# A change to a kernel

A Trainium2 kernel in raw Bass. Each change is traced through the code before it is run; then its result is given, and at the end why.

## The inputs

From the reference program:

~~~python
D_MODEL = 1024
BATCH = 1
SEQ = 256
DEPTH = 1
DEC_BATCH = 8
DEC_SEQ = 4
PAST_LEN = 2048
PAGE_SIZE = 128
D_MIX = D_MODEL
W_RWKV = D_MIX // 2
N_R = 64
H_R = W_RWKV // N_R
LORA_W = D_MODEL // 16
LORA_A = D_MODEL // 16
LORA_G = D_MODEL // 8
R_PROJ = 3 * W_RWKV + LORA_W + LORA_A + LORA_G
GN_EPS = 64e-5
W_GDN = D_MIX - W_RWKV
D_G = 128
H_G = W_GDN // D_G
GDN_CONV_DIM = 3 * W_GDN
CONV_W = 4
G_PROJ = GDN_CONV_DIM + W_GDN + 2 * H_G
P_TOT = R_PROJ + G_PROJ
GDN_CHUNK = 64
N_MEM = 256
H_X = 4
D_X = D_MODEL // H_X
N_EXPERTS = 32
TOP_K = 4
D_FF = D_MODEL
SWIGLU_LIMIT = 7.0
SWIGLU_ALPHA = 1.702
MOE_BLOCK = 128
RMS_EPS = 1e-6
kernel_name = 'hymba_rwkv7_gdn_memx_moe_step'
F32 = jnp.float32
~~~

The reference program's inputs, by name, type and shape:

~~~text
x_prompt: float32 [1, 256, 1024]
x_sample: float32 [8, 4, 1024]
mem_prompt: float32 [1, 256, 1024]
state_rwkv: float32 [1, 8, 8, 64, 64]
state_rwkv_shift: float32 [1, 8, 1792]
state_gdn: float32 [1, 8, 4, 128, 128]
state_gdn_conv: float32 [1, 8, 3, 1536]
cache_mem_k: float32 [1, 8, 256, 4, 256]
cache_mem_v: float32 [1, 8, 256, 4, 256]
norm_mix: float32 [1, 1024]
w_in: float32 [1, 1024, 3848]
mu_shift: float32 [1, 1792]
w0: float32 [1, 512]
w2_decay: float32 [1, 64, 512]
a0: float32 [1, 512]
a2_iclr: float32 [1, 64, 512]
g2_gate: float32 [1, 128, 512]
k_k: float32 [1, 512]
k_a: float32 [1, 512]
r_k: float32 [1, 8, 64]
lnx_w: float32 [1, 512]
lnx_b: float32 [1, 512]
conv_w: float32 [1, 4, 1536]
a_log: float32 [1, 4]
dt_bias: float32 [1, 4]
gdn_norm_w: float32 [1, 128]
w_out: float32 [1, 1024, 1024]
norm_cross: float32 [1, 1024]
norm_mem: float32 [1, 1024]
wq_x: float32 [1, 1024, 1024]
wk_x: float32 [1, 1024, 1024]
wv_x: float32 [1, 1024, 1024]
wo_x: float32 [1, 1024, 1024]
norm_ffn: float32 [1, 1024]
router_w: float32 [1, 1024, 32]
router_b: float32 [1, 32]
w1_e: float32 [1, 32, 1024, 2048]
b1_e: float32 [1, 32, 2048]
w2_e: float32 [1, 32, 1024, 1024]
b2_e: float32 [1, 32, 1024]
final_norm: float32 [1024]
~~~

## The kernel

This version passes the check below. Parts that the changes do not touch are left out, as marked.

~~~python
from contextlib import ExitStack
import concourse.bass as bass
from concourse import mybir
F32 = mybir.dt.float32
I32 = mybir.dt.int32
ALU = mybir.AluOpType
ACT = mybir.ActivationFunctionType
AXX = mybir.AxisListType.X
P = 128
D = 1024
KC = D // P
TP, NB, TS = 256, 8, 4
# ... lines 13 to 16 left out
HG, DG = 4, 128
# ... lines 18 to 30 left out
HX, DX = 4, 256
NE, TOPK = 32, 4
RMS_EPS = 1e-6
GN_EPS = 64e-5
LIMIT, ALPHA = 7.0, 1.702
# ... lines 36 to 65 left out
        def sb(st, name, shape, dt=F32, side="left"):
            return st.enter_context(nc.sbuf_tensor(name, shape, dt, side=side))
        ps = outer.enter_context(nc.psum_tensor("ps", [P, 8, 512], F32))
        ident = sb(outer, "ident", [P, P])
# ... lines 70 to 82 left out
class Ahead:
# ... lines 84 to 91 left out
    def half(self, sp, dst, name, done, j):
        v = self.a[name][0].rearrange("(c p) n -> p c n", c=KC)
        cols = slice(512 * j, 512 * j + 512)
        sp.dma_start(dst[:, :, cols], v[:, :, cols]).then_inc(done[j], 16)
# ... lines 96 to 98 left out
    def whole(self, sp, dst, name, done):
        sp.dma_start(dst[:, :, :], self.a[name][0].rearrange("(p c) n -> p c n", c=KC)).then_inc(done, 16)
    def more(self):
        self.wb = self.sb(self.outer, "wb", [P, KC, D], side="right")
    def experts(self):
        self.wc, self.wd = (self.sb(self.outer, n, [P, HK, 2 * D], side="right") for n in ("wc1", "wd1"))
# ... lines 105 to 108 left out
        self.w1_d = w1_view(self.a)
        self.w2_d = self.a["w2_e"][0].rearrange("e (h p c) n -> h p e c n", h=2, c=HK)
    def first_experts(self, sp):
        a = self.a
        sp.dma_start(self.rw, a["router_w"][0].rearrange("(p c) e -> p c e", c=KC)).then_inc(self.rt_in, 16)
        sp.dma_start(self.gfx, a["norm_ffn"][0].rearrange("(h p c) -> p h c", h=2, c=HK)).then_inc(self.rt_in, 16)
        sp.dma_start(self.rb, a["router_b"][0].partition_broadcast(P)).then_inc(self.rt_in, 16)
        load_w1(sp, a, self, 1)
        for h in range(2):
            sp.dma_start(self.w2[:, h].unsqueeze(1), self.w2_d[h][:, 0:1]).then_inc(self.w2_in[h], 16)
        for h, w in enumerate((self.wc, self.wd)):
            sp.dma_start(w[:, :, :].unsqueeze(1), self.w1_d[h][:, 1:2]).then_inc(self.w1_in1[h], 16)
# ... lines 121 to 186 left out
S_BE, S_G, S_GC, S_NEG, S_EG, S_KT, S_GL, S_X, S_Y, S_U, S_DT, S_AL = range(12)
WC = CW - 1 + TP + NB * (CW - 1 + TS)
# ... lines 189 to 209 left out
def front(nc, a, out, sb, ps, ident, ones, x, g8, eps, m):
    with ExitStack() as st:
# ... lines 212 to 242 left out
        with ExitStack() as s0:
            h_tm = sb(s0, "h_tm", [P, 3, D])
            x_sq, x_root, x_h, x_turned = (sem(n) for n in ("x_sq", "x_root", "x_h", "x_turned"))
            x_chain = Count(sem("x_chain"))
            with nc.Block() as block:
# ... lines 248 to 274 left out
                def _(act):
                    act.wait_ge(masks.sem, 1)
                    nc.scalar.activation(stat[:, 0, 3:4], eps[:, 0:1], ACT.Sqrt)
                    for i, (_, n) in enumerate(TILES):
# ... lines 279 to 282 left out
                        nc.scalar.activation(stat[:n, i, 1:2], stat[:n, i, 0:1], ACT.Sqrt, bias=eps[:n, 0:1],
                                             scale=1.0 / D).then_inc(x_root, 1)
# ... lines 285 to 325 left out
        th = [rw3[:, j * HG * WC:(j + 1) * HG * WC].rearrange("p (i w) -> p i w", i=HG) for j in range(2)]
# ... lines 327 to 334 left out
        th_ready, z_done, z_t, wl_ready = (sem(n) for n in ("th", "z", "z_t", "wl"))
# ... lines 336 to 346 left out
        with nc.Block() as block:
# ... lines 348 to 597 left out
            def _(act):
                def empty(t):
# ... lines 600 to 602 left out
                    if q.kind == "r":
# ... lines 604 to 609 left out
                        nc.scalar.copy(last[:, q.i, :], src[:, TP - 1::TS]).then_inc(ev, 1)
                    elif q.kind == "ba":
                        nc.scalar.copy(ba[:, :], src).then_inc(ev, 1)
# ... lines 613 to 622 left out
                    else:
                        nc.scalar.activation(m.zt[:, q.i, :], src, ACT.Copy, scale=0.5).then_inc(ev, 1)
                def exps(p):
# ... lines 626 to 628 left out
                    for dst, j, s in ((px, 0, 1.0), (pc, 1, 1.0), (pi, 1, -1.0)):
                        nc.scalar.activation(dst[:, p, 0:TP].rearrange("p (i t) -> p i t", i=2), v[:, :, j, :],
                                             ACT.Exp, scale=s).then_inc(p_ready, 1)
                act.wait_ge(turned_ok, 3)
                for t in range(len(seq)):
                    empty(t)
                    if t == 2:
                        act.wait_ge(mixed, 2)
                        nc.scalar.activation(thx[0:64, :], xm[0:64, 12, :], ACT.Tanh).then_inc(th_ready, 1)
                        nc.scalar.activation(sg[:, :], xm[:, 13, :], ACT.Tanh, scale=0.5).then_inc(th_ready, 1)
# ... lines 639 to 643 left out
                    elif t == 4:
                        for i, (_, n) in enumerate(TILES):
                            act.wait_ge(z_done, i + 1)
                            nc.scalar.activation(wl[:n, i, :], ps[:n, 3 + i, :], ACT.Tanh, scale=0.5).then_inc(z_t, 1)
                    elif t == 6:
                        act.wait_ge(sq_ready, 1)
                        for p in pairs:
                            act.wait_ge(a_done, p + 1)
                            nc.scalar.activation(av[:, p, :], ps[:, p, 0:T], ACT.Tanh, bias=rkc[:, p:p + 1],
                                                 scale=0.5).then_inc(a_t, 1)
                    elif t == 8:
# ... lines 655 to 658 left out
                        for i in range(2):
                            nc.scalar.activation(stat[:, i, 1:2], stat[:, i, 0:1], ACT.Sqrt, bias=eps[:, 0:1],
                                                 scale=1.0 / D).then_inc(mem_root, 1)
                    elif t == 10:
                        for p in pairs:
                            act.wait_ge(g_done, p + 1)
                            nc.scalar.copy(m.gate[:, p, :], ps[:, 2 + p, 0:T]).then_inc(gate_ok, 1)
# ... lines 666 to 668 left out
                    elif t == 14:
                        act.wait_ge(cs_done, 5)
                        v = ps[:, 4, 0:256].rearrange("p (q j t) -> p q j t", q=4, j=2)
                        for dst, j, s in ((px, 0, 1.0), (pc, 1, 1.0), (pi, 1, -1.0)):
                            nc.scalar.activation(dst[:, :, TP:], v[:, :, j, :], ACT.Exp, scale=s).then_inc(p_ready, 1)
# ... lines 674 to 680 left out
                    elif t == 16:
# ... lines 682 to 684 left out
                        nc.scalar.activation(sc[:, S_U, :], sc[:, S_Y, :], ACT.Exp, scale=-1.0).then_inc(ex, 1)
                        act.wait_ge(ex, 1)
                        nc.scalar.activation(sc[:, S_U, :], sc[:, S_U, :], ACT.Ln, bias=1.0).then_inc(ln, 1)
                    elif t in (18, 19):
                        act.wait_ge(mem_t, t - 17)
                        for c in range(4 * (t - 18), 4 * (t - 18) + 4):
                            at = NM * (c % 2)
                            ins = nc.scalar.activation(m.hTm[:, c, :], ps[:, 1 + c % 4 // 2, at:at + NM], ACT.Copy,
                                                       scale=g8[:, 2, c:c + 1])
# ... lines 694 to 705 left out
                    elif t == 21:
                        act.wait_ge(convd, 2)
                        nc.scalar.activation(th[0][:, :, 0:WV], cv[:, k_t, 0:WV], ACT.Tanh).then_inc(th_v, 1)
                    elif t == 22:
                        act.wait_ge(sq, 1)
                        nc.scalar.activation(th[0][:, :, 0:WV], cv[:, k_t, 0:WV], ACT.Square).then_inc(sqd, 1)
                    elif t == 23:
                        act.wait_ge(convd, 4)
                        nc.scalar.activation(th[1][:, :, 0:WV], cv[:, q_t, 0:WV], ACT.Tanh).then_inc(th_v, 1)
# ... lines 715 to 717 left out
                    elif t == 25:
                        act.wait_ge(sq, 2)
                        nc.scalar.activation(th[1][:, :, 0:WV], cv[:, q_t, 0:WV], ACT.Square).then_inc(sqd, 1)
# ... lines 721 to 723 left out
                    elif t == 28:
                        act.wait_ge(convd, 6)
                        nc.scalar.activation(th[0][:, :, 0:WV], cv[:, v_t, 0:WV], ACT.Tanh).then_inc(th_v, 1)
                act.wait_ge(ev, len(seq))
                nc.scalar.activation(thz, m.zt[:, :, :], ACT.Tanh).then_inc(zth, 1)
# ... lines 729 to 733 left out
            def _(dve):
# ... lines 735 to 901 left out
                nc.vector.tensor_tensor(sc[:, S_KT, :], sc[:, S_GL, :], sc[:, S_GC, :], ALU.subtract).then_inc(gm_ok, 1)
# ... lines 903 to 929 left out
def invert(nc, sb, ps, ident, m, name, flats, mb, gmx, tinv, tinvg):
    with ExitStack() as st:
# ... lines 932 to 955 left out
        with nc.Block() as block:
# ... lines 957 to 970 left out
            def _(dve):
# ... lines 972 to 974 left out
                nc.vector.tensor_tensor(tr[2], over(m.id64[:, :], U), tr[2], ALU.subtract).then_inc(init, 1)
                nc.vector.memset(tinvg[high, :, low], 0.0)
                dve.wait_ge(init, 1)
                for lv, g in steps:
                    dve.wait_ge(z_done[g], lv)
                    nc.vector.tensor_tensor(tr[g], tr[g], out_of(("Z", lv, g)), ALU.subtract).then_inc(z_ok[g], 1)
# ... lines 981 to 986 left out
            def _(act):
                nc.scalar.copy(gd[low], gmx[low, :, 0, low]).then_inc(gd_ok, 1)
                nc.scalar.copy(gd[high], gmx[high, :, 0, high]).then_inc(gd_ok, 1)
                act.wait_ge(m.state_out, 16 * PAIRS)
                for kind, lv, g in order:
                    if kind == "T":
                        act.wait_ge(t_done[g], lv)
                        nc.scalar.copy(tt[g], out_of((kind, lv, g))).then_inc(t_ok[g], 1)
                    if kind == "X":
                        act.wait_ge(x_done[g], lv)
                        nc.scalar.copy(xt[g], out_of((kind, lv, g))).then_inc(x_ok[g], 1)
                act.wait_ge(n_done, 1)
                nc.scalar.copy(tt[2][low], blocks(ps[:, n_bank, :])[low]).then_inc(n_ok, 1)
                act.wait_ge(p_done, 1)
                nc.scalar.copy(xt[2][high], blocks(ps[:, p_bank, :])[high]).then_inc(p_ok, 1)
            @block.tensor
            def _(pe):
# ... lines 1004 to 1007 left out
                for i, (kind, lv, g) in enumerate(order):
# ... lines 1009 to 1024 left out
                    dst = out_of((kind, lv, g))
# ... lines 1026 to 1035 left out
class MemoryKV:
    NW = 2
    def __init__(self, nc, a, a_out, sb, st, sem, ident, ps, hTm, kT, vtm):
        self.nc, self.ident, self.ps, self.hTm, self.kT, self.vtm = nc, ident, ps, hTm, kT, vtm
# ... lines 1040 to 1080 left out
    def take(self, act, kind, j):
# ... lines 1082 to 1084 left out
        else:
            if kind == "k" and j >= 2:
                act.wait_ge(self.stored[j % 2], 16 * (j // 2))
            dst = self.k_tm[:, j % 2] if kind == "k" else self.vtm[:, :, DX * j:DX * j + DX]
            ins = self.nc.scalar.copy(dst, self.ps[:, 6, :].rearrange("p (i n) -> p i n", i=2))
        ins.then_inc(self.kept, 1)
def sample_step(nc, a, out, sb, ps, ident, ones, m):
    with ExitStack() as st:
# ... lines 1093 to 1129 left out
        with nc.Block() as block:
# ... lines 1131 to 1276 left out
            def _(dve):
# ... lines 1278 to 1300 left out
                nc.vector.tensor_tensor(tinv[:, :, :], over(ident[:], 3), tinv[:, :, :], ALU.subtract).then_inc(in_ok, 1)
# ... lines 1302 to 1313 left out
                nc.vector.tensor_tensor(tinv[:, :, :], tinv[:, :, :],
                                        ps[:, 7, 0:3 * P].rearrange("p (u t) -> p u t", u=3), ALU.subtract).then_inc(z_ok, 1)
# ... lines 1316 to 1364 left out
            def _(act):
# ... lines 1366 to 1368 left out
                nc.scalar.copy(stt[:, :, :].rearrange("p u t -> p (u t)"), ps[:, 7, 0:3 * P]).then_inc(t_ok, 1)
                kv.take(act, "k", 0)
                act.wait_ge(x_done, 1)
                nc.scalar.copy(sxt[:, :, :].rearrange("p u t -> p (u t)"), ps[:, 3, 0:3 * P]).then_inc(x_ok, 1)
                for p, b in ((1, 1), (3, 5)):
                    act.wait_ge(turned, p + 1)
                    nc.scalar.copy(mst[:, p].rearrange("p b v -> p (b v)"), ps[:, b, :]).then_inc(kept[1], 1)
# ... lines 1376 to 1378 left out
                nc.scalar.activation(zg1[:, :], ps[:, 5, 0:DG], ACT.Copy, scale=m.sc[:, S_EG, 8:9]).then_inc(zg_ok, 1)
                kv.take(act, "turn", 1)
                kv.take(act, "k", 2)
                for h in range(2, HG):
                    for e in range(NB):
                        ins = nc.scalar.activation(sst[:, h, e, :], sst[:, h, e, :], ACT.Copy,
                                                   scale=m.glb[:, NB * h + e:NB * h + e + 1])
# ... lines 1386 to 1389 left out
def prompt_chunks(nc, out, sb, ps, ident, ones, m):
    with ExitStack() as st:
# ... lines 1392 to 1406 left out
        with ExitStack() as s1:
# ... lines 1408 to 1419 left out
            with nc.Block() as block:
# ... lines 1421 to 1476 left out
                def _(dve):
                    for q in by_dve:
# ... lines 1479 to 1498 left out
                        else:
                            u = PAIRS * q[1]
                            dst = mb if q[0] == "mb" else mk
# ... lines 1502 to 1510 left out
                def _(act):
                    def turn(q):
                        act.wait_ge(pe_done, order.index(q) + 1)
                        b = ps[:, bank[q], :]
                        for h in range(HG):
                            u = 4 * q[1] + h
                            if q[0] == "kt":
                                ins = nc.scalar.activation(kt[:, u, :], b[:, P * h:P * h + P], ACT.Copy,
                                                           scale=m.sc[:, S_KT, u:u + 1])
                            elif q[0] == "vt":
                                ins = nc.scalar.copy(vt[:, u, :], b[:, P * h:P * h + P])
                        if q[0] in ("bt", "at"):
                            dst = be_tm if q[0] == "bt" else ka_tm
# ... lines 1524 to 1550 left out
        with nc.Block() as block:
# ... lines 1552 to 1622 left out
            def _(act):
                for c in range(NCR):
                    i = c // 2
                    act.wait_ge(r_done, c + 1)
                    nc.scalar.copy(flat(rr[:, :, :]), ps[:, 0, 0:256]).then_inc(r_ok, 1)
                    if c == 2:
                        act.wait_ge(ks_done, 2)
                        for h in range(HG):
                            ins = nc.scalar.activation(qs[:, h, :], ps[:, 5, P * h:P * h + P], ACT.Copy,
                                                       scale=m.sc[:, S_EG, 4 + h:5 + h])
                        ins.then_inc(qs_ok, 1)
                    if c == 1:
                        act.wait_ge(o_done, 1)
                        nc.scalar.copy(flat(m.y_g[:, 0:4, :]), ps[:, 7, :]).then_inc(o_ok, 1)
                    act.wait_ge(y_done, c + 1)
                    nc.scalar.copy(flat(m.y_r[:, PAIRS * c:PAIRS * c + PAIRS, :]), ps[:, 2, 0:256]).then_inc(y_ok, 1)
# ... lines 1639 to 1679 left out
def read_out(nc, out, sb, ps, ident, eps, m, ahead):
    with ExitStack() as st:
# ... lines 1682 to 1691 left out
        with nc.Block() as block:
# ... lines 1693 to 1707 left out
            def _(act):
                act.wait_ge(v_ok, 1)
                nc.scalar.activation(mom[:, 2, :], mom[:, 1, :], ACT.Sqrt, bias=eps[:, 1:2], scale=1.0 / NR).then_inc(
                    root, 1)
                act.wait_ge(v_ok, 2)
                nc.scalar.activation(mom[:, 3, 0:9], mom[:, 3, 0:9], ACT.Sqrt, bias=eps[:, 0:1],
                                     scale=1.0 / DG).then_inc(root, 1)
# ... lines 1715 to 1785 left out
def project_add(nc, sb, ps, ident, x, yT, wt, w_in, name, load):
    with ExitStack() as st:
# ... lines 1788 to 1791 left out
        with nc.Block() as block:
# ... lines 1793 to 1820 left out
            def _(act):
                act.wait_ge(summed, 4)
                nc.scalar.copy(part[:, :], ps[:, 4, 0:DX]).then_inc(part_ok, 1)
# ... lines 1824 to 1832 left out
def attention(nc, a, out, ahead, sb, ps, ident, ones, x, g8, stat, eps, kT, vtm):
    with ExitStack() as st:
        sem = semaphores(nc, st, "at")
        oT = sb(st, "oT", [P, KC, T])
        with ExitStack() as s0:
# ... lines 1838 to 1845 left out
            with ExitStack() as s1:
# ... lines 1847 to 1850 left out
                with nc.Block() as block:
# ... lines 1852 to 1884 left out
                    def _(act):
                        for c in range(1, KC, 2):
                            act.wait_ge(turned, c + 1)
                            nc.scalar.activation(hT[:, c, :], ps[:, c % 4, 0:T], ACT.Copy,
                                                 scale=g8[:, 1, c:c + 1]).then_inc(kept[1], 1)
# ... lines 1890 to 1896 left out
                        nc.scalar.activation(rstd[:, 2:3], ps[:, 7, 0:1], ACT.Sqrt, bias=eps[:, 0:1],
                                             scale=1.0 / D).then_inc(root_ok, 1)
                        act.wait_ge(sq_ok, 3)
                        nc.scalar.activation(rstd[:, 0:2], stat[:, 0:2, 0], ACT.Sqrt, bias=eps[:, 0:1],
                                             scale=1.0 / D).then_inc(root_ok, 1)
# ... lines 1902 to 1916 left out
def attend(nc, sb, ps, ident, qT, kT, v, oT, rstd, hT, qm, cache):
    with ExitStack() as st:
# ... lines 1919 to 1934 left out
        with nc.Block() as block:
# ... lines 1936 to 2085 left out
            def _(act):
# ... lines 2087 to 2104 left out
                for h in range(HX):
                    act.wait_ge(o_done, h + 1)
                    nc.scalar.copy(oT[:, 2 * h:2 * h + 2, 0:TP], ps[:, out_bank[h], :].rearrange("p (c t) -> p c t", c=2))
                act.wait_ge(so_done, 1)
                nc.scalar.copy(os_[:, :], ps[:, 2, 0:DX]).then_inc(so_ok, 1)
class Cache:
    def __init__(self, nc, a, sb, st, wb):
# ... lines 2112 to 2114 left out
        self.slot_in = [sem(f"in{j}") for j in range(9)]
        self.kd = a["cache_mem_k"][0].rearrange("b (i p) h d -> b p i (h d)", p=P)
        self.vd = a["cache_mem_v"][0].rearrange("b (i p) h d -> b p i (h d)", p=P)
    def load_k(self, sp, b):
        sp.dma_start(self.slots[b], self.kd[b]).then_inc(self.slot_in[b], 16)
    def load_v(self, sp, b):
        j = (NB + b) % 9
        sp.dma_start(self.slots[j], self.vd[b]).then_inc(self.slot_in[j], 16)
    def k_at(self, b):
        return self.slots[b], (self.slot_in[b], 16)
    def v_at(self, b):
        j = (NB + b) % 9
        return self.slots[j], (self.slot_in[j], 32 if b else 16)
CAP = 64
HK = 4
NQ = P
LIST = 2 * NE
def w1_view(a):
    return a["w1_e"][0].rearrange("e (h p c) n -> h p e c n", h=2, c=HK)
def load_w1(sp, a, ahead, h):
    w = (ahead.wa, ahead.wb)[h]
    sp.dma_start(w[:, :, :].rearrange("p (c g) n -> p c (g n)", g=2).unsqueeze(1),
                 w1_view(a)[h][:, 0:1]).then_inc(ahead.w1_in[h], 16)
def experts(nc, a, out, ahead, sb, ps, ident, ones, x, g8, stat, eps):
    with ExitStack() as st:
        sem = semaphores(nc, st, "mo")
        w2, w1_d, w2_d = ahead.w2, ahead.w1_d, ahead.w2_d
        w1 = [[w[:, :, :].rearrange("p (c g) n -> p c (g n)", g=2) for w in (ahead.wa, ahead.wb)],
              [w[:, :, :] for w in (ahead.wc, ahead.wd)]]
        w1_in, w2_in = [ahead.w1_in, ahead.w1_in1], ahead.w2_in
        gfx, big = ahead.gfx, ahead.big
        h_tm = sb(st, "eh_tm", [P, 2, D])
        code = big[:, 3976:3976 + 3 * NE].rearrange("p (i e) -> p i e", i=3)
        gate = sb(st, "gate_e", [P, 3, NE])
        tab = sb(st, "tab", [1, LIST + 2], I32)
        base, iota = big[:, 3848:3912], big[:, 3912:3976]
        pick = sb(st, "pick", [P, 2, CAP])
# ... lines 2152 to 2157 stand in the diff
        gsel = sb(st, "gsel", [P, 3, 2, CAP])
        gT = sb(st, "gT", [P, 3, P])
        off = sb(st, "off", [P, 3])
        offs = sb(st, "offs", [P, 3, 4])
        y = sb(st, "y", [P, 512])
        slots = [w.rearrange("p c n -> p (c n)") for w in (w1[0] + [w2[:, :, :, :].rearrange("p h c n -> p (h c) n")] + w1[1])]
        slot_in = [*ahead.w1_in, w2_in[0], *ahead.w1_in1]
        half_in = [sem(f"half_in{u}") for u in range(2)] + [w2_in[1]] + [sem(f"half_in{u}") for u in range(3, 5)]
        b1_in = [sem(f"b1_in{s}") for s in range(2)]
        w1_half, w2_half = sem("w1_half"), sem("w2_half")
        w1_done, cmb_done, gath_done, gt_done, at_done, w2_done = (
            sem(n) for n in ("w1_done", "cmb_done", "gath_done", "gt_done", "at_done", "w2_done"))
        th_ok, at_ok, y_ok = (sem(n) for n in ("th_ok", "at_ok", "y_ok"))
        hg_ok, act_ok, add_ok, sel_ok, xT_ok, g_ok, gt_ok, glu_ok, off_ok, offs_ok = (
            sem(n) for n in ("hg_ok", "act_ok", "add_ok", "sel_ok", "xT_ok", "g_ok", "gt_ok", "glu_ok", "off_ok",
                             "offs_ok"))
        b1_d = a["b1_e"][0].rearrange("e (g r n) -> g r e n", g=2, n=512)
        def load_b1(sp, e, s):
            for g in range(2):
                sp.dma_start(b1[CAP * g:CAP * g + 2, s].unsqueeze(1), b1_d[g][:, e]).then_inc(b1_in[s], 16)
        fy = [h_tm[:, 0, :], h_tm[:, 1, :], w1[1][1][:, 1, 0:D]]
# ... lines 2179 to 2185 left out
        def as_w1(u):
            return slots[u % 5].rearrange("p (c n) -> p c n", c=HK)
        def as_w2(u):
            return slots[u % 5].rearrange("p (h c n) -> p h c n", h=2, c=HK)
        def landed(more, u):
            first = sum(1 for v in range(5, u + 1) if v % 5 == u % 5)
            second = sum(1 for v in range(5, u + 1) if v % 5 == u % 5 and v % 3 == 2)
            if u % 5 == 2:
                return 128 * more + 144 + 16 * first, 128 * more + 144 + 16 * second
            return 64 * more + 80 + 16 * first, 16 * second
# ... lines 2196 to 2214 left out
        def take_x(dst, c, b):
            nc.vector.tensor_tensor(dst, ps[:, b:b + 2, 0:4 * CAP].rearrange("p h (e t) -> p h e t", e=4),
                                    over(over(gfx[:, :, c], 4, 2), CAP, 3), ALU.mult).then_inc(xT_ok, 1)
# ... lines 2218 to 2229 left out
        with ExitStack() as rt:
# ... lines 2231 to 2265 left out
            with nc.Block() as block:
                @block.sync
                def _(sp):
# ... lines 2269 to 2271 left out
                    for s in range(2):
                        load_b1(sp, slice(s, s + 1), s)
                    load_w1(sp, a, ahead, 0)
                    def expert(k):
                        if isinstance(k, int):
                            return slice(k, k + 1)
                        return bass.ds(sp.value_load(tab[0:1, bass.ds(k, 1)], min_val=0, max_val=NE - 1), 1)
                    def next_w1(k, s):
                        e = expert(k + 2)
                        for h in range(2):
                            sp.wait_ge((w1_half, w1_done)[h], k + 1)
                            sp.dma_start(w1[s % 2][h].unsqueeze(1), w1_d[h][:, e]).then_inc(w1_in[s % 2][h], 16)
                            if h == 0:
                                load_b1(sp, e, s % 2)
                    def next_w2(k):
                        e = expert(k + 1)
                        for h in range(2):
                            sp.wait_ge((w2_half, w2_done)[h], k + 1)
                            sp.dma_start(w2[:, h].unsqueeze(1), w2_d[h][:, e]).then_inc(w2_in[h], 16)
                    for s in range(8):
                        next_w1(s, s)
                        next_w2(s)
                    sp.wait_ge(tab_ok, 1)
                    more = extra_rounds(sp)
                    with sp.Fori(0, more) as j:
# ... lines 2297 to 2317 stand in the diff
                        dst = (out[1].rearrange("b t d -> (b t) d") if i == 2 else
                               out[0][0].rearrange("(i p) d -> i p d", p=P)[i])
                        sp.dma_start(dst, fy[i][:TILES[i][1], :]).then_inc(stored, 16)
                    sp.wait_ge(stored, 48)
                @block.gpsimd
                def _(pool):
# ... lines 2324 to 2331 left out
                    step(nc.gpsimd.iota(iota[:, :], [[1, CAP]], 0, 0, allow_small_or_imprecise_dtypes=True))
                    step(nc.gpsimd.iota(lists[:, 0, :], [[-NE, 4]], 0, 1, allow_small_or_imprecise_dtypes=True))
                    step(nc.gpsimd.memset(gT[:, :, :], 0.0))
                    nc.gpsimd.memset(base[:, 0:NE], 1.0).then_inc(placed, 1)
                    zero_dead(nc, st)
                @block.tensor
                def _(pe):
# ... lines 2339 to 2344 left out
                    def logits(c):
# ... lines 2346 to 2349 left out
                        return nc.tensor.matmul(ps[:NE, 4, 0:T], rw[:, c, :], hT[:, c, :], start=(c == 0),
                                                stop=(c == KC - 1))
                    def turn_logits():
                        pe.wait_ge(lgT_ok, 1)
                        for i, (t0, n) in enumerate(TILES[:2]):
                            nc.tensor.matmul(ps[:n, 5 + i, 0:NE], lgT[:, t0:t0 + n], ident[:NE, :NE], start=True, stop=True)
                        for j, r in enumerate(quarter):
                            ins = nc.tensor.matmul(ps[r, 7, NE:2 * NE], lgT[:, TP:T], ident[:NE, :NE], start=True,
                                                   stop=True, tile_position=(0, NS * j))
                        ins.then_inc(lg_turned, 1)
                    def combine(i, b):
                        if i == 2:
                            for j in (0, 2, 1, 3):
                                r = slice(CAP * (j // 2), CAP * (j // 2) + CAP)
                                ins = nc.tensor.matmul(ps[NS * j:NS * j + NS, b, 0:DX], gT[r, 2, NS * j:NS * j + NS],
                                                       y[r, DX * (j % 2):DX * (j % 2) + DX], start=True, stop=True,
                                                       tile_position=(CAP * (j // 2), NS * j))
                        else:
                            for half in range(2):
# ... lines 2369 to 2375 stand in the diff
                            wu, wd = w1[s % 2], w2
                            w1_ok = [(sem, 64 * j + 16 * p + 16) for sem in w1_in[s % 2]]
                            w2_ok = [(sem, 16 * k + 16) for sem in w2_in]
                        else:
                            wu, wd = [as_w1(u), as_w1(u + 1)], as_w2(u + 2)
                            w1_ok = [(slot_in[(u + h) % 5], landed(j, u + h)[0]) for h in range(2)]
                            w2_ok = [((slot_in, half_in)[h][(u + 2) % 5], landed(j, u + 2)[h]) for h in range(2)]
# ... lines 2383 to 2388 left out
                        for g in range(2):
                            r = slice(CAP * g, CAP * g + 2)
                            for half in range(2):
                                ins = nc.tensor.matmul(ps[CAP * half:CAP * half + CAP, g, :], pick[r, half, :],
                                                       b1[r, s % 2, :], start=True, stop=False)
                        for h in range(2):
                            pe.wait_ge(*w1_ok[h])
                            for c in range(HK):
                                for g in range(2):
                                    for half in range(2):
                                        c0 = D * g + 512 * half
                                        ins = nc.tensor.matmul(ps[CAP * half:CAP * half + CAP, g, :], xe[:, h, c, :],
                                                               wu[h][:, c, c0:c0 + 512], start=False,
                                                               stop=(h == 1 and c == HK - 1))
                            if h == 0:
                                ins.then_inc(w1_half, 1)
                            if h == 0 and first:
                                pe.wait_ge(hit_ok, 1)
# ... lines 2407 to 2412 stand in the diff
                            pe.wait_ge(tab_ok, 1)
                        combine(0, 6)
                        if more_x:
                            pe.wait_ge(sel_ok, 2 * j + 2 * o + s // 4 + 2)
                            pe.wait_ge(xT_ok, k + 4)
# ... lines 2418 to 2427 stand in the diff
                            ins = nc.tensor.transpose(ps[:, 1, P * i:P * i + P], gsel[:, i].rearrange("p r t -> p (r t)"),
# ... lines 2429 to 2445 stand in the diff
                    for c in range(KC):
                        ins = logits(c)
                        if c + 3 < KC:
                            turn(c + 3)
                        if c == 2:
                            pe.wait_ge(rep_ok, 1)
# ... lines 2452 to 2462 left out
                    for i in range(3):
                        for j in range(i):
                            nc.tensor.matmul(ps[:, i, 0:NE], ones[:, :], mask[:, j, :], start=(j == 0), stop=False)
                        lhs, n = (stri4.rearrange("p j t -> p (j t)"), NS) if i == 2 else (stri, P)
                        ins = nc.tensor.matmul(ps[:, i, 0:NE], lhs, mask[:n, i, :], start=(i == 0), stop=True)
# ... lines 2468 to 2479 left out
                    for j in range(3):
                        for half in range(2):
                            ins = nc.tensor.matmul(ps[sides[half], 7, P * j:P * j + P], gate[:, j, :], ident[:], start=True,
                                                   stop=True, tile_position=(0, CAP * half))
# ... lines 2484 to 2490 left out
                        counted, 1)
                    for s in range(8):
                        item(0, 0, s, True)
                    pe.wait_ge(tab_ok, 1)
                    more = extra_rounds(pe)
# ... lines 2496 to 2503 stand in the diff
                    pe.wait_ge(add_ok, 3 * n)
                    for i in (0, 2, 1):
                        combine(i, last_bank[i])
                    pe.wait_ge(xs_ok, 1)
                    for j in range(4):
# ... lines 2509 to 2512 left out
                def _(act):
                    def keep(c):
                        act.wait_ge(turned, c + 1)
                        nc.scalar.activation(hT[:, c, :], ps[:, c % 4, 0:T], ACT.Copy,
                                             scale=g8[:, 3, c:c + 1]).then_inc(kept[1], 1)
                    def square(i):
                        n = TILES[i][1]
                        nc.scalar.activation(h_tm[:n, i % 2, :], x[:n, i, :], ACT.Square,
# ... lines 2521 to 2529 left out
                    nc.scalar.activation(rstd[:, 2:3], ps[:, 7, 0:1], ACT.Sqrt, bias=eps[:, 0:1],
                                         scale=1.0 / D).then_inc(root_ok, 1)
                    for i in range(2):
                        nc.scalar.activation(rstd[:, i:i + 1], stat[:, i, 0:1], ACT.Sqrt, bias=eps[:, 0:1],
                                             scale=1.0 / D).then_inc(root_ok, 1)
                    keep(7)
                    act.wait_ge(inv_ok, 1)
                    for i in range(2):
                        nc.scalar.activation(h_tm[:, i, :].rearrange("t (h c p) -> t h c p", h=2, c=HK),
                                             x[:, i, :].rearrange("t (h p c) -> t h c p", h=2, c=HK), ACT.Copy,
                                             scale=rstd[:, i:i + 1]).then_inc(h_ok, 1)
                    act.wait_ge(spread, 1)
                    nc.scalar.activation(hs, ps[:, 5, 0:DX].rearrange("p (m c) -> p c m", c=HK), ACT.Copy,
                                         scale=rstd[:, 2:3]).then_inc(h_ok, 1)
                    nc.scalar.copy(xs, ps[:, 5, 0:DX])
                    act.wait_ge(shifted, 2)
                    nc.scalar.activation(top[:, :, 4:8], top[:, :, 4:8], ACT.Exp).then_inc(ex, 1)
                    act.wait_ge(masked, 1)
                    nc.scalar.copy(mrep, over(mask, 4, 2)).then_inc(m_ok, 1)
                    act.wait_ge(g_turned, 1)
# ... lines 2550 to 2569 stand in the diff
                        if i == 2:
                            act.wait_ge(back, 1)
                        else:
                            act.wait_ge(added, i + 1)
                        nc.scalar.activation(fy[i][:n, :], whole[i], ACT.Square, accum_out=stat[:n, i, 0:1]).then_inc(
                            squared, 1)
                        act.wait_ge(squared, at + 1)
                        nc.scalar.activation(stat[:n, i, 1:2], stat[:n, i, 0:1], ACT.Sqrt, bias=eps[:n, 0:1],
                                             scale=1.0 / D).then_inc(rooted, 1)
                @block.vector
                def _(dve):
                    def add(i, b, done=None):
                        v, w = ((xs, ps[:, b, 0:DX]) if i == 2 else
                                (x[:, i, :].rearrange("p (h d) -> p h d", h=2), ps[:, b:b + 2, :]))
                        nc.vector.tensor_tensor(v, v, w, ALU.add).then_inc(add_ok if done is None else done, 1)
                    def listed_at(k):
                        if isinstance(k, int):
                            return slice(k, k + 1)
                        return bass.ds(dve.value_load(tab[0:1, bass.ds(k, 1)], min_val=0, max_val=NE - 1), 1)
                    def codes(e):
# ... lines 2590 to 2596 stand in the diff
                        nc.vector.tensor_scalar(hl[:, :], ps[:, 1, :], LIMIT, -LIMIT, ALU.min, ALU.max)
                        if more_x:
                            dve.wait_ge(cmb_done, 3 * k + 1)
                            add(0, 6)
                        dve.wait_ge(th_ok, k + 1)
                        nc.vector.scalar_tensor_tensor(hg[:, :], th[:, :], 1.0, hg[:, :], ALU.add, ALU.mult).then_inc(
                            glu_ok, 1)
                        dve.wait_ge(glu_ok, k + 1)
                        nc.vector.scalar_tensor_tensor(hl[:, :], hl[:, :], 1.0, hg[:, :], ALU.add, ALU.mult).then_inc(
                            act_ok, 1)
                        if not more_x:
                            dve.wait_ge(cmb_done, 3 * k + 1)
                            add(0, 6)
                        dve.wait_ge(cmb_done, 3 * k + 2)
                        add(1, 6 if more_x else 3)
                        dve.wait_ge(cmb_done, 3 * k + 3)
                        add(2, 0)
                        dve.wait_ge(gt_done, k + 1)
                        nc.vector.tensor_copy(gT[:, :, :].rearrange("p i t -> p (i t)"), ps[:, 1, 0:3 * P]).then_inc(
                            gt_ok, 1)
                        if more_x:
                            dve.wait_ge(gath_done, k + 5)
                            take_x(new_x(s), s % 4, 3)
                        if more_x or s < 7:
                            e = listed_at(k + 1)
                            nc.vector.tensor_scalar(off[:, :], codes(e), base_of(k + 1), None,
                                                    ALU.subtract).then_inc(off_ok, 1)
                            dve.wait_ge(off_ok, k + 2)
                            weigh(e)
                        if more_x:
                            nc.vector.tensor_scalar(offs[:, :, s % 4], codes(listed_at(k + 8)), base_of(k + 8), None,
                                                    ALU.subtract).then_inc(offs_ok, 1)
                        if more_x and s % 4 == 3:
                            dve.wait_ge(offs_ok, k + 1)
                            select()
                    for half in range(2):
                        r = slice(CAP * half, CAP * half + CAP)
                        nc.vector.tensor_copy(pick[r, :, :], over(ident[r, CAP * half:CAP * half + 2], CAP, 2))
# ... lines 2635 to 2645 left out
                    nc.vector.tensor_copy(lgT, ps[:NE, 4, 0:T]).then_inc(lgT_ok, 1)
# ... lines 2647 to 2659 left out
                    d.step(dve, nc.vector.tensor_tensor(one, over(over(iota[:, 0:NE], TOPK), 3),
                                                        over(idf[:, :, 0:TOPK], NE, 3), ALU.is_equal))
                    nc.vector.tensor_tensor(top[:, :, 4:8], top[:, :, 0:4], over(top[:, :, 0], 4, 2),
                                            ALU.subtract).then_inc(shifted, 1)
# ... lines 2664 to 2668 left out
                    d.step(dve, nc.vector.scalar_tensor_tensor(q[:, Q_E:Q_E + 1], q[:, Q_OFF:Q_OFF + 1], -float(NE),
                                                               lists[:, 0, 0:1], ALU.mult, ALU.add))
                    nc.vector.tensor_scalar(q[:, Q_OFF:Q_OFF + 1], q[:, Q_OFF:Q_OFF + 1], float(CAP), None, ALU.mult)
                    d.step(dve, nc.vector.tensor_scalar(q[:, Q_E:Q_E + 1], q[:, Q_E:Q_E + 1], float(NE), None, ALU.add))
                    dve.wait_ge(ranked, 1)
                    d.step(dve, nc.vector.scalar_tensor_tensor(code[:, :, :], ps[:, 0:3, 0:NE], 1.0, mask, ALU.add,
                                                               ALU.mult))
                    nc.vector.tensor_scalar(off[:, :], code[:, :, 0], 1.0, None, ALU.subtract).then_inc(off_ok, 1)
                    d.step(dve, nc.vector.tensor_scalar(offs[:, :, :], code[:, :, 0:4], 1.0, None, ALU.subtract))
# ... lines 2678 to 2683 left out
                    d.step(dve, nc.vector.tensor_tensor(one, one, over(top[:, :, 4:8], NE, 3), ALU.mult))
# ... lines 2685 to 2692 left out
                    d.step(dve, nc.vector.tensor_scalar(offs[:, :, :], code[:, :, 4:8], 1.0, None, ALU.subtract))
# ... lines 2694 to 2700 left out
                                                        ALU.mult))
                    nc.vector.tensor_scalar(q[:, 7:8], q[:, Q_POS + 1:Q_POS + 2], 1.0 / 8, NE / 8 - 1 + 7.0 / 16,
                                            ALU.mult, ALU.add)
                    d.step(dve, nc.vector.tensor_tensor(q[:, Q_POS:Q_POS + 1], q[:, Q_POS:Q_POS + 1], q[:, 6:7], ALU.add))
                    nc.vector.tensor_scalar(q[:, 5:6], q[:, Q_OFF:Q_OFF + 1], 5.0 * CAP, None, ALU.subtract)
                    d.step(dve, nc.vector.tensor_scalar(hit[:, 0, :], iota[:, 0:NE], q[:, Q_POS:Q_POS + 1], None,
# ... lines 2707 to 2713 stand in the diff
                    nc.vector.tensor_copy(tab[0:1, NE:LIST], ps[0:1, 6, 0:NE])
                    nc.vector.tensor_scalar(base[:, NE:LIST], ps[:, 6, NE:2 * NE], 5.0 * CAP + 1.0, None,
                                            ALU.add).then_inc(tab_ok, 1)
                    dve.wait_ge(off_ok, 1)
                    weigh(slice(0, 1))
                    for s in range(8):
                        item(0, 0, s, True)
                    dve.wait_ge(tab_ok, 1)
                    more = extra_rounds(dve)
                    with dve.Fori(0, more) as j:
                        for s in range(8):
# ... lines 2725 to 2732 stand in the diff
                    dve.wait_ge(gf_in, 16)
                    for at, i in enumerate(ends):
                        n = TILES[i][1]
                        dve.wait_ge(rooted, at + 1)
                        nc.vector.reciprocal(stat[:n, i, 2:3], stat[:n, i, 1:2]).then_inc(inverted, 1)
                        dve.wait_ge(inverted, at + 1)
# ... lines 2739 to 2755 left out
    arrays, ins, outs = {}, {}, []
# ... lines 2757 to 2759 left out
        ins[name] = nc.dram_tensor(f"in_{name}_dram", arr.shape, _mybir.dt.from_np(arr.dtype),
                                   kind="ExternalInput").ap()
# ... lines 2762 to 2766 left out
~~~

## The check

Each version is built for the chip and then run in the instruction-level simulator with its race detector on. The run must end, and the outputs must be finite and agree with the reference within bounds. A version can fail by a data race, a semaphore race, a deadlock, NaN or inf, wrong values, a read of memory that it has not written, or a refusal by the build. The simulator fills memory that was never written with NaN and refuses most reads of bytes that still belong to an earlier tile. The race detector takes semaphore waits and drains, with what follows from them, as order. Queue order serves between TensorE's matmuls and transposes, except in the row-tile case below; on another engine it does not order a compute instruction's write after an earlier compute instruction's read, whatever the distance. It also counts as data races, when nothing orders them, two engines on one PSUM bank and 32-partition quadrant, reads included; two matmuls from different row tiles of one tiling mode into one bank and quadrant; and two Pool instructions in which different Q7 cores both read or both write the same 16 partitions, the cores being counted from each operand's start partition. A wait on an engine's compute instruction covers its earlier compute instructions. Most reads of SBUF or PSUM bytes last written under another tensor's name are refused, padding included.

## Change 1, to the kernel above

~~~diff
--- before.py
+++ after.py
@@ -2152,6 +2152,7 @@
         xeT = big[:, 0:2048].rearrange("p (a b h t) -> p a b h t", a=4, b=4, h=2)
         hg, hl, th = (big[:, 2048 + 512 * j:2560 + 512 * j] for j in range(3))
         xs = big[:, 3584:3840]
+        th2 = h_tm[:, 0, 0:512]
         sel = x[:, 2, 0:768].rearrange("p (i e t) -> p i e t", i=3, e=4)
         hs = x[:, 2, 768:1024].rearrange("p (c m) -> p c m", c=HK)
         b1 = sb(st, "b1", [CAP + 2, 2, 512])
@@ -2297,21 +2298,29 @@
                         for s in range(8):
                             next_w1(8 * j + 8 + s, s)
                             next_w2(8 * j + 8 + s)
-                    for t in range(15):
+                    def ring_w2(t):
                         k = 8 * more + 8 + t
                         e = expert(k + 1)
                         sp.wait_ge(w1_half, k + 1)
                         for h in range(2):
                             sp.dma_start(as_w2(3 * t + 5)[:, h].unsqueeze(1), w2_d[h][:, e]).then_inc(
                                 (slot_in, half_in)[h][(3 * t + 5) % 5], 16)
-                        if t < 14:
-                            e = expert(k + 2)
-                            load_b1(sp, e, t % 2)
-                            for h in range(2):
-                                u = 3 * t + 6 + h
-                                sp.wait_ge((w1_done, w2_done)[h], k + 1)
-                                sp.dma_start(as_w1(u).unsqueeze(1), w1_d[h][:, e]).then_inc(slot_in[u % 5], 16)
-                    sp.wait_ge(w1_done, 8 * more + 24)
+                    def ring_w1(t):
+                        k = 8 * more + 8 + t
+                        e = expert(k + 2)
+                        sp.wait_ge(w1_half, k + 1)
+                        load_b1(sp, e, t % 2)
+                        for h in range(2):
+                            u = 3 * t + 6 + h
+                            sp.wait_ge((w1_done, w2_done)[h], k + 1)
+                            sp.dma_start(as_w1(u).unsqueeze(1), w1_d[h][:, e]).then_inc(slot_in[u % 5], 16)
+                    for t in range(13):
+                        ring_w2(t)
+                        ring_w1(t)
+                    ring_w1(13)
+                    ring_w2(13)
+                    ring_w2(14)
+                    sp.wait_ge(w2_done, 8 * more + 23)
                     sp.dma_start(gf, a["final_norm"].partition_broadcast(P)).then_inc(gf_in, 16)
                     for at, i in enumerate(ends):
                         sp.wait_ge(normed, at + 1)
@@ -2369,7 +2378,24 @@
                                 r = slice(CAP * half, CAP * half + CAP)
                                 ins = nc.tensor.matmul(ps[:, b + half, :], gT[r, i, :], y[r, :], start=True, stop=True)
                         ins.then_inc(cmb_done, 1)
-                    def item(j, o, s, more_x, u=None):
+                    def second(act_t, wd, w2_ok):
+                        actT = act_t.rearrange("p (c h t) -> p c h t", c=HK, h=2)
+                        for h in range(2):
+                            pe.wait_ge(*w2_ok[h])
+                            for c in range(HK):
+                                for half in range(2):
+                                    ins = nc.tensor.matmul(ps[CAP * half:CAP * half + CAP, 2, :], actT[:, c, h, :],
+                                                           wd[:, h, c, 512 * half:512 * half + 512],
+                                                           start=(h == 0 and c == 0), stop=(h == 1 and c == HK - 1))
+                            if h == 0:
+                                ins.then_inc(w2_half, 1)
+                        ins.then_inc(w2_done, 1)
+                    def turn_act(k):
+                        pe.wait_ge(act_ok, k + 1)
+                        for c in range(HK):
+                            ins = nc.tensor.transpose(ps[:, 5, P * c:P * c + P], hl[:, c::HK], ident[:])
+                        ins.then_inc(at_done, 1)
+                    def item(j, o, s, more_x, u=None, left=None, leave=False):
                         k, first = 8 * j + 8 * o + s, o == 0 and s == 0
                         xe, p = expert_x(s), 4 * o + s // 2
                         if u is None:
@@ -2407,6 +2433,9 @@
                                 nc.tensor.matmul(ps[:, 6, 0:2 * NE], ones[:], hit[:, 1:3, :].rearrange("p j m -> p (j m)"),
                                                  start=True, stop=True).then_inc(listed, 1)
                         ins.then_inc(w1_done, 1)
+                        if left is not None:
+                            second(th[:, :], *left)
+                            turn_act(k)
                         pe.wait_ge(y_ok, k + 1)
                         if first:
                             pe.wait_ge(b2_in, 32)
@@ -2418,10 +2447,8 @@
                             gather(s % 4, 3)
                             pe.wait_ge(add_ok, 3 * k + 1)
                         combine(1, 6 if more_x else 3)
-                        pe.wait_ge(act_ok, k + 1)
-                        for c in range(HK):
-                            ins = nc.tensor.transpose(ps[:, 5, P * c:P * c + P], hl[:, c::HK], ident[:])
-                        ins.then_inc(at_done, 1)
+                        if left is None:
+                            turn_act(k)
                         combine(2, 0)
                         pe.wait_ge(g_ok, k + 1)
                         for i in range(3):
@@ -2429,17 +2456,9 @@
                                                       ident[:])
                         ins.then_inc(gt_done, 1)
                         pe.wait_ge(at_ok, k + 1)
-                        actT = th[:, :].rearrange("p (c h t) -> p c h t", c=HK, h=2)
-                        for h in range(2):
-                            pe.wait_ge(*w2_ok[h])
-                            for c in range(HK):
-                                for half in range(2):
-                                    ins = nc.tensor.matmul(ps[CAP * half:CAP * half + CAP, 2, :], actT[:, c, h, :],
-                                                           wd[:, h, c, 512 * half:512 * half + 512],
-                                                           start=(h == 0 and c == 0), stop=(h == 1 and c == HK - 1))
-                            if h == 0:
-                                ins.then_inc(w2_half, 1)
-                        ins.then_inc(w2_done, 1)
+                        if leave:
+                            return wd, w2_ok
+                        second(th[:, :] if left is None else th2, wd, w2_ok)
                     for c in range(3):
                         turn(c)
                     pe.wait_ge(ahead.rt_in, 48)
@@ -2496,8 +2515,10 @@
                     with pe.Fori(0, more) as j:
                         for s in range(8):
                             item(j, 1, s, True)
-                    for t in range(16):
+                    for t in range(14):
                         item(more, 1 + t // 8, t % 8, t < 12, 3 * t)
+                    left = item(more, 2, 6, False, 3 * 14, leave=True)
+                    item(more, 2, 7, False, 3 * 15, left=left)
                     n = 8 * more + 24
                     pe.wait_ge(y_ok, n + 1)
                     pe.wait_ge(gt_ok, n + 1)
@@ -2550,20 +2571,35 @@
                     act.wait_ge(placed, 1)
                     nc.scalar.copy(gT[sides[0], :, :].rearrange("p i t -> p (i t)"), ps[sides[0], 7, 0:3 * P])
                     nc.scalar.copy(gT[sides[1], :, :].rearrange("p i t -> p (i t)"), ps[sides[1], 7, 0:3 * P]).then_inc(gt_ok, 1)
-                    def item(k):
+                    def bend(k, dst):
                         act.wait_ge(hg_ok, k + 1)
-                        nc.scalar.activation(th[:, :], hg[:, :], ACT.Tanh, scale=ALPHA / 2).then_inc(th_ok, 1)
+                        nc.scalar.activation(dst, hg[:, :], ACT.Tanh, scale=ALPHA / 2).then_inc(th_ok, 1)
+                    def keep_act(k, dst):
                         act.wait_ge(at_done, k + 1)
-                        nc.scalar.copy(th[:, :], ps[:, 5, :]).then_inc(at_ok, 1)
+                        nc.scalar.copy(dst, ps[:, 5, :]).then_inc(at_ok, 1)
+                    def keep_y(k):
                         act.wait_ge(w2_done, k + 1)
                         nc.scalar.activation(y[:, :], ps[:, 2, :], ACT.Copy, scale=0.5).then_inc(y_ok, 1)
+                    def item(k):
+                        bend(k, th[:, :])
+                        keep_act(k, th[:, :])
+                        keep_y(k)
                     for s in range(8):
                         item(s)
                     act.wait_ge(tab_ok, 1)
-                    rounds = act.value_load(tab[0:1, LIST + 1:LIST + 2], min_val=NE // 8 - 1, max_val=LIST // 8 - 2)
+                    rounds = act.value_load(tab[0:1, LIST + 1:LIST + 2], min_val=NE // 8 - 2, max_val=LIST // 8 - 3)
                     with act.Fori(0, rounds) as j:
                         for s in range(8):
                             item(8 * j + 8 + s)
+                    for s in range(6):
+                        item(8 * rounds + 8 + s)
+                    k = 8 * rounds + 14
+                    bend(k, th[:, :])
+                    keep_act(k, th[:, :])
+                    bend(k + 1, th2)
+                    keep_y(k)
+                    keep_act(k + 1, th2)
+                    keep_y(k + 1)
                     nc.scalar.activation(stat[:, 0, 3:4], eps[:, 0:1], ACT.Sqrt)
                     for at, i in enumerate(ends):
                         n = TILES[i][1]
@@ -2590,7 +2626,7 @@
                         return code[:, :, e].rearrange("p i o -> p (i o)")
                     def base_of(k):
                         return base[:, k:k + 1] if isinstance(k, int) else base[:, bass.ds(k, 1)]
-                    def item(j, o, s, more_x):
+                    def item(j, o, s, more_x, th=th):
                         k = 8 * j + 8 * o + s
                         dve.wait_ge(w1_done, k + 1)
                         nc.vector.tensor_scalar(hg[:, :], ps[:, 0, :], LIMIT, None, ALU.min).then_inc(hg_ok, 1)
@@ -2707,7 +2743,7 @@
                                                         ALU.is_equal))
                     nc.vector.tensor_scalar(hit[:, 1, :], hit[:, 0, :], q[:, Q_E:Q_E + 1], None, ALU.mult)
                     nc.vector.tensor_scalar(hit[:, 2, :], hit[:, 0, :], q[:, 5:6], None, ALU.mult).then_inc(hit_ok, 1)
-                    nc.vector.tensor_copy(tab[0:1, LIST + 1:LIST + 2], q[0:1, 7:8])
+                    nc.vector.tensor_scalar(tab[0:1, LIST + 1:LIST + 2], q[0:1, 7:8], 1.0, None, ALU.subtract)
                     nc.vector.tensor_scalar(tab[0:1, LIST:LIST + 1], q[0:1, 7:8], 2.0, None, ALU.subtract)
                     nc.vector.tensor_copy(tab[0:1, 0:NE], iota[0:1, 0:NE])
                     dve.wait_ge(listed, 1)
@@ -2725,8 +2761,9 @@
                             item(j, 1, s, True)
                     for s in range(8):
                         item(more, 1, s, True)
-                    for s in range(8):
+                    for s in range(7):
                         item(more, 2, s, s < 4)
+                    item(more, 2, 7, False, th2)
                     for at, i in enumerate(ends):
                         dve.wait_ge(cmb_done, 24 * more + 73 + at)
                         add(i, last_bank[i], xs_ok if i == 2 else added)
~~~

### Trace

1. The hunks, in order.
- A new view `th2 = h_tm[:, 0, 0:512]` (tensor `eh_tm`).
- SP: the 15-trip ring loop becomes `ring_w2`/`ring_w1`, 13 paired trips, then w1(13), w2(13), w2(14). The wait before the `gf` load becomes `w2_done`.
- PE: `second`, `turn_act`, and `left`/`leave` in `item`. The last two items are called apart.
- ACT: `bend`, `keep_act`, `keep_y`, a loop of `rounds` one shorter, then six items and a hand-ordered pair.
- DVE: an `item` argument `th`, `tab[LIST+1]` now q7 - 1, and the last item on `th2`.

2. Item counts. Let m = `more` and R = 8m. PE runs 8 + R + 14 + 2 = R+24 items. `item(more, 2, 6, ...)` has k = R+22 and `item(more, 2, 7, ...)` has k = R+23. DVE runs 8 + R + 8 + 7 + 1, the same total. For ACT, `tab[LIST]` is q7 - 2 = m and `tab[LIST+1]` is now q7 - 1 = m+1. Its items are 8 + 8(m+1) + 6 + 2 = R+24. The first after its loop is 8(m+1)+8 = R+16, and `k = 8 * rounds + 14` is R+22. The counts agree.

3. Can the integer conversion break rounds = m+1? q7 is pos/8 + 3 + 7/16. With integer pos the fraction is an odd number of sixteenths, so it never sits on .5, and subtracting 1 or 2 first shifts the converted result by exactly that. The old bounds 3..6 become 2..5, shifted with the value. The write still precedes the instruction carrying `tab_ok`, on which ACT waits.

4. SP order at the end of the ring. Trip t loads w2 of item t+1 into slot (3t+5)%5, and w1 of item t+2 into slots (3t+6)%5 and (3t+7)%5. Trip 0: u=5 in slot 0 after `w1_half` R+9, u=6 in slot 1 after `w1_done` R+9, u=7 in slot 2 after `w2_done` R+9. Trip 12: u=41 slot 1, u=42 slot 2, u=43 slot 3. Then `ring_w1(13)`: u=45 slot 0 after `w1_done` R+22, u=46 slot 1 after `w2_done` R+22. Item 13 uses u=39, 40, 41 (slots 4, 0, 1), so the slot 0 and slot 1 readers are finished. `ring_w2(13)`: u=44, slot 4, after `w1_half` R+22, which covers the u=39 readers. `ring_w2(14)`: u=47, slot 2, after `w1_half` R+23, which covers the u=42 readers.

5. Do the reordered loads upset `landed`? Each slot's sequence is still ascending: slot 4 gets 39 then 44, slot 0 gets 40 then 45, slot 1 gets 41 then 46, slot 2 gets 42 then 47. The per-slot and per-half counts therefore stay the same, and an earlier load has landed before its consumer lets the next start. `load_b1` at t=13 writes b1[1]. Its readers in item 13 precede `w1_half` R+22, and `ring_w1` itself waits for that.

6. Could the new SP order deadlock? `ring_w1(13)` needs `w2_done` R+22 from item 13, whose u=41 load came in trip 12. Item 14 needs only u=42 and 43 before it returns by `leave`. Item 15 then needs 45 and 46, issued first, and `second` needs 44, whose own wait is only for item 13's `w1_half`. u=47 waits for item 14's `w1_half`. No cycle forms.

7. The cross-engine order over the pair. PE item 14: w1, `combine(0,6)`, `combine(1,3)`, `turn_act`, `combine(2,0)`, gsel transposes, `at_ok` R+23, return. DVE finishes item 14 from these alone, since its last PE wait is `gt_done` R+23. ACT does bend(14) and keep_act(14), then waits at bend(15). PE item 15 w1 gives `w1_done` R+24, and DVE gives `hg_ok` R+24. ACT writes `th2` and gives `th_ok` R+24, so DVE reaches `act_ok` R+24 with no wait on a combine, because its `add(0, 6)` stands after `act_ok` when `more_x` is false. Meanwhile PE runs `second(th)` to `w2_done` R+23, then `turn_act`, then waits `y_ok` R+24. ACT's keep_y(14) supplies that; the final `y_ok >= n+1` shows one initial increment. keep_act(15) follows on `at_done` R+24. Everything progresses.

8. `th` and bank 2. Does `second(th)` race with ACT? PE waited `at_ok` R+23 before returning, and ACT's next tanh goes to `th2`, so `th` is untouched. Bank 2 was last read by keep_y(13), covered by item 14's `y_ok` R+23. Item 15's own `second` writes bank 2 after item 14's value was read, by `y_ok` R+24.

9. `y` and bank 5. keep_y(14) overwrites `y` only after `w2_done` R+23, later on PE than item 14's three combines. keep_y(15) waits R+24, after item 15's combines. Bank 5 is rewritten by item 15's `turn_act` after PE has seen `at_ok` R+23, so keep_act(14)'s read is over. `hl` is rewritten by DVE after `w1_done` R+24, which follows the item 14 transposes on PE.

10. Moving `turn_act` ahead of the combines. `combine(2, 0)` writes bank 0, which DVE read for `hg`, and the gsel transposes write bank 1, which DVE read for `hl`. Both still follow the `act_ok` wait. The opening waits of `item` (lines 2383 to 2388) are left out, but the b1/w1 matmuls stay in place and the combines come only later. Accumulation in bank 2 stays one uninterrupted group per half, on separate quadrants, with the same start flags as before.

11. `th2` over `h_tm`. Is row 0 still needed as gather input? Gathers stand under `more_x`, last true at t=11. ACT writes `th2` after `hg_ok` R+24, which follows `w1_done` R+24 and so all earlier PE reads. Bytes and tensor name are consistent: ACT writes all [128, 512] before DVE reads them. keep_act(15) overwrites after DVE's read, by `act_ok`, PE, `at_done`. PE reads after `at_ok` R+24. The final Square into `fy[0]` follows keep_y(15), hence `w2_done` R+24. The operands are SBUF fp32, legal for ACT, DVE and TensorE.

12. The `gf` load. Its destination is in left-out lines. The old wait `w1_done` R+24 covered both w1(15) and, earlier on PE, w2(14). `w2_done` R+23 is now incremented after w1(15) and at the end of w2(14). The Trainium skill's TensorE page has matmuls completing in program order, so this covers the same reads. `fy[2]` lies in slot 4, read by u=44, and is written only after ACT's final `w2_done`.

13. Names: `th=th` in the DVE `item` binds the outer view at definition, and `left`, `second` and `keep_act` shadow nothing printed. No new allocation is made.

14. Forecast: the riskiest new access is the `th2` tanh write over normalized activations. `w1_done` R+24 through `hg_ok` closes it, and `w2_done` R+24 closes its reuse as `fy[0]`. No fault is found, so a pass is expected.

Verdict before the run: it passes the check (chance of passing: 92 in 100).

### Result

The version passed the check. It also gave the right result on a Trainium2 chip.

## Why change 1 passed

A near version failed with a data race:

~~~text
RaceCondition: Single-core race (core 0)
WRITE(wd1) without proper synchronization with prior op READ(wd1) which is PE instruction #5065, but this WRITE is only synchronized with PE instructions through #5064. The current op is SDMA packets on HWDGE queue of SP (qSPDynamicHW) engines 0,1,2,3,4,5,6,7,8,9,10,11,12,13,14,15 (#298 on engine 0).
Prior Instruction I-9913 :  PE Matmult wait:S[ah_w1b_in1]>=R[PE_tmp_9745] out=[dt.float32@ps_set+1024:[[4096, 64], [1, 512]]] in=[dt.float32@wd1_set:[[8192, 128], [1, 512]], dt.float32@kvb_set+3072:[[4128, 128], [1, 64]]] start_tensor_calc=True stop_tensor_calc=False tile_size=(128, 64) tile_position=(0, 0) 
[cut]
~~~

From that version to this one:

~~~diff
--- before.py
+++ after.py
@@ -2321,5 +2321,5 @@
                     ring_w2(13)
                     ring_w2(14)
-                    sp.wait_ge(w1_done, 8 * more + 24)
+                    sp.wait_ge(w2_done, 8 * more + 23)
                     sp.dma_start(gf, a["final_norm"].partition_broadcast(P)).then_inc(gf_in, 16)
                     for at, i in enumerate(ends):
~~~

The easiest place to break was the guard on SP's load into `gf`. Previously item R+22 (R = 8 * more) ran its whole second matmul before item R+23's first, so `w1_done` at R+24 also covered it. Now `item(more, 2, 6, False, 3 * 14, leave=True)` returns early, and the last item runs `second(th[:, :], *left)` after `ins.then_inc(w1_done, 1)`. Its weights are `as_w2(44)`, slot 44 % 5 = 4, which is `ahead.wd`, tensor `wd1`.

The near version kept `sp.wait_ge(w1_done, 8 * more + 24)`. The race detector reported a WRITE(wd1) by SP's queue, synchronized only through PE #5064, against PE #5065. That matmul reads `wd1`, starts a group at `ps_set+1024` (bank 2) and waits on `ah_w1b_in1`: it fits the first matmul of the deferred `second`. The message prints no `gf`, and its definition is left out, so the write is likely that load.

`sp.wait_ge(w2_done, 8 * more + 23)` is met only by the end of the deferred `second`. The deciding rule, from the code and message, is that a wait covers that PE instruction and earlier ones, never a later one. The TensorE page supports this: matmuls complete in program order. The near version on a chip: not run.

The trace in hindsight. The forecast was right. Step 12 decided it: it saw that `w1_done` at R+24 formerly covered the second matmul of item R+22, and that `w2_done` at R+23 now comes after both it and the last first matmul. Step 12 rested on left-out lines for the place of `gf`, and it did not say that the old wait would have raced here; the message's `wd1` likely settles the place. Step 10 left the unseen opening waits of `item` open, and the pass shows no simulator fault from them. The chip's right result is separate evidence for the rounding in step 3 and the handover in step 7.

To carry over. When work is deferred past another item's completion increment, recheck every wait on that increment that was standing in for the deferred reads, especially where a DMA reuses their buffer.
